# A change to a kernel

A Trainium2 kernel in Tile for eight cores. Each change is traced through the code before it is run; then its result is given, and at the end why.

## The inputs

From the reference program:

~~~python
D_MODEL = 2048
BATCH = 1
SEQ = 512
DEPTH = 1
D_MIX = D_MODEL
SSD_WIDTH = D_MIX // 2
ATT_WIDTH = D_MIX - SSD_WIDTH
SSD_HEAD_DIM = 64
SSD_HEADS = SSD_WIDTH // SSD_HEAD_DIM
SSD_GROUPS = 2
SSD_STATE = 128
SSD_CHUNK = 128
CONV_WIDTH = 4
CONV_CH = SSD_WIDTH + 2 * SSD_GROUPS * SSD_STATE
ATT_HEAD_DIM = 64
ATT_HEADS = ATT_WIDTH // ATT_HEAD_DIM
ATT_KV_HEADS = 4
ATT_GROUP = ATT_HEADS // ATT_KV_HEADS
KV_WIDTH = ATT_KV_HEADS * ATT_HEAD_DIM
CMP_BLOCK = 32
CMP_STRIDE = 16
CMP_HIDDEN = 256
SEL_BLOCK = 64
N_SELECT = 16
WINDOW = 512
Q_BLOCK = 128
N_BRANCH = 3
ROPE_THETA = 500000.0
ROPE_DIM = ATT_HEAD_DIM // 4
D_FF = -((-8 * D_MODEL) // (3 * 256)) * 256
NORM_EPS = 1e-6
NEG_INF = -1e30
FORCE_SCORE = 1e4
IN_WIDTHS = (SSD_WIDTH, CONV_CH, SSD_HEADS, ATT_WIDTH, KV_WIDTH, KV_WIDTH, KV_WIDTH, KV_WIDTH, KV_WIDTH, KV_WIDTH, ATT_HEADS * N_BRANCH)
D_IN = sum(IN_WIDTHS)
kernel_name = 'hymba_ssd_nsa_hybrid_block'
_drawn_inputs = setup_float32
def setup_float32(seed: int = 0) -> dict:
    key = jax.random.key(0)
    k = jax.random.split(key, 24)
    f32 = jnp.float32
    L = DEPTH
    def dense(kk, shape, fan_in):
        return jax.random.normal(kk, shape, f32) * fan_in ** -0.5
    def gain(kk, shape):
        return 1.0 + 0.05 * jax.random.normal(kk, shape, f32)
    dt = jnp.exp(jax.random.uniform(k[5], (L, SSD_HEADS), f32, math.log(1e-3), math.log(1e-1)))
    return {
        'x': jax.random.normal(k[0], (BATCH, SEQ, D_MODEL), f32),
        'attn_norm_w': gain(k[1], (L, D_MODEL)),
        'w_in': dense(k[2], (L, D_MODEL, D_IN), D_MODEL),
        'conv_w': dense(k[3], (L, CONV_WIDTH, CONV_CH), CONV_WIDTH),
        'conv_b': 0.01 * jax.random.normal(k[4], (L, CONV_CH), f32),
        'dt_bias': dt + jnp.log(-jnp.expm1(-dt)),
        'a_log': jnp.log(jax.random.uniform(k[6], (L, SSD_HEADS), f32, 1.0, 16.0)),
        'd_skip': 1.0 + 0.1 * jax.random.normal(k[7], (L, SSD_HEADS), f32),
        'ssd_norm_w': gain(k[8], (L, SSD_WIDTH)),
        'cmp_w1_k': dense(k[9], (L, CMP_BLOCK * ATT_HEAD_DIM, CMP_HIDDEN), CMP_BLOCK * ATT_HEAD_DIM),
        'cmp_w2_k': dense(k[10], (L, CMP_HIDDEN, ATT_HEAD_DIM), CMP_HIDDEN),
        'cmp_w1_v': dense(k[11], (L, CMP_BLOCK * ATT_HEAD_DIM, CMP_HIDDEN), CMP_BLOCK * ATT_HEAD_DIM),
        'cmp_w2_v': dense(k[12], (L, CMP_HIDDEN, ATT_HEAD_DIM), CMP_HIDDEN),
        'cmp_pe_k': 0.1 * jax.random.normal(k[13], (L, CMP_BLOCK, ATT_HEAD_DIM), f32),
        'cmp_pe_v': 0.1 * jax.random.normal(k[14], (L, CMP_BLOCK, ATT_HEAD_DIM), f32),
        'w_out': dense(k[15], (L, D_MIX, D_MODEL), D_MIX),
        'ffn_norm_w': gain(k[16], (L, D_MODEL)),
        'w_gate': dense(k[17], (L, D_MODEL, D_FF), D_MODEL),
        'w_up': dense(k[18], (L, D_MODEL, D_FF), D_MODEL),
        'w_down': dense(k[19], (L, D_FF, D_MODEL), D_FF),
        'final_norm_w': gain(k[20], (D_MODEL,)),
    }
def setup_float32(seed=0):
    import zlib
    import numpy as np
    out = dict(_drawn_inputs(seed))
    spreads = {}
    factors = {'conv_b': 6.661, 'cmp_pe_k': 33.153, 'cmp_pe_v': 3.48}
    for name, (base, spread) in spreads.items():
        noise = np.random.default_rng([zlib.crc32(name.encode()), seed]).standard_normal(out[name].shape)
        drawn = base * np.exp(spread * noise) if base else spread * noise
        out[name] = jnp.asarray(drawn.astype(out[name].dtype))
    for name, factor in factors.items():
        out[name] = (out[name] * factor).astype(out[name].dtype)
    return out
def setup_inputs():
    return {k: jnp.asarray(v).astype(jnp.bfloat16) for k, v in setup_float32(0).items()}
~~~

## The kernel

This version passes the check below. Parts that the changes do not touch are left out, as marked.

~~~python
import numpy as np
import ml_dtypes
from concourse import mybir
import concourse.bass as bass
BF = mybir.dt.bfloat16
F32 = mybir.dt.float32
ACT = mybir.ActivationFunctionType
ALU = mybir.AluOpType
AX = mybir.AxisListType
ALL = [list(range(8))]
EIGHT = ("core_a", "core_b", "hbm")
NEG = -float(2.0 ** 99)
EPS = 1e-6
EXPSET = "exp_and_others"
def input_shard_spec():
    return {
        "w_gate": (None, None, EIGHT),
        "w_up": (None, None, EIGHT),
        "w_down": (None, EIGHT, None),
        "w_out": (None, None, EIGHT),
        "dt_bias": (None, EIGHT),
        "a_log": (None, EIGHT),
        "ssd_norm_w": (None, EIGHT),
        "ffn_norm_w": (None, EIGHT),
        "final_norm_w": (EIGHT,),
    }
# ... lines 27 to 63 left out
def kernel(tc, ins, outs):
    nc = tc.nc
    V, S, G, T, SP = nc.vector, nc.scalar, nc.gpsimd, nc.tensor, nc.sync
    E = mybir.EngineType
# ... lines 68 to 74 left out
    with tc.sbuf_pool(name="ar", bufs=1) as arp, tc.sbuf_pool(name="sb", bufs=1) as sb, \
            tc.psum_pool(name="pmm", bufs=3) as pmm, \
            tc.psum_pool(name="pat", bufs=3) as pat, \
            tc.psum_pool(name="psm", bufs=1) as psm, \
            tc.psum_pool(name="pxc", bufs=1) as pxc, \
            tc.manual_schedule(engines={E.PE, E.DVE, E.Activation, E.SP}):
        def big(shape, name):
            return pmm.tile(shape, F32, name=name, tag="mm")
        def att(shape, name):
            return pat.tile(shape, F32, name=name, tag="at")
        smb = psm.tile([128, 2, 512], BF, name="smb")
        turn = [0]
        def med(shape, dt, name):
            s_ = smb[:, turn[0]]
            turn[0] ^= 1
            n = int(np.prod(shape[1:]))
            s_ = s_[:, 0:n] if dt == BF else s_.bitcast(F32)[:, 0:n]
            if len(shape) == 3:
                return s_.rearrange("p (a b) -> p a b", a=shape[1])
            if len(shape) == 4:
                return s_.rearrange("p (a b c) -> p a b c", a=shape[1], b=shape[2])
            return s_
        xcb = pxc.tile([128, 512], F32, name="xcb")
        XOFF = {"stp": 0, "rbp": 0, "vec": 256, "hidk": 320, "hidv": 384, "cpk": 472, "cpv": 256, "acp": 448, "ysq": 456, "hsp": 460, "fsp": 464}
        def xch(shape, dt, name):
            o_ = XOFF[name if name[:3] == "hid" else name[:3]]
            n = int(np.prod(shape[1:]))
            s_ = xcb[:, o_:o_ + n] if dt == F32 else xcb[:, o_:o_ + n // 2].bitcast(BF)
            if len(shape) == 3:
                return s_.rearrange("p (a b) -> p a b", a=shape[1])
            if len(shape) == 4:
                return s_.rearrange("p (a b c) -> p a b c", a=shape[1], b=shape[2])
            return s_
        def run(gen):
            for _ in gen:
                pass
        def weave(*gens):
            live = list(gens)
            while live:
                for x_ in list(live):
                    if next(x_, "end") == "end":
                        live.remove(x_)
        def seq(*gens):
            for x_ in gens:
                yield from x_
        def gate(tile, dep):
            V.tensor_copy(tile, dep)
        def collect(dsts, srcs, pats, key):
            with tc.collective(replica_groups=ALL, shared_outs=list(dsts), sems=len(dsts)) as cc:
                ns = [cc.remote_dma_broadcast_einops(d, s_, remote_sem=sm_, **{key: p_}) for d, s_, p_, sm_ in zip(dsts, srcs, pats, cc.sems)]
                for d, n, sm_ in zip(dsts, ns, cc.sems):
                    cc.wait_inc(sm_, n, acquire=[d])
        def ag(dst, src):
            collect([dst], [src], ["R p f -> S p R f"], "repeat")
        S.preload_act_table_set(EXPSET)
        idt = sb.tile([128, 128], BF, name="idt")
        rowsa = sb.tile([128, 128], BF, name="rowsa")
        V.memset(rowsa[:], 0.0)
        xq = arp.tile([128, 1024], BF, name="xq", offset=82208)
# ... lines 134 to 136 left out
        cf = sb.tile([128, cf_np.shape[1]], F32, name="cf")
        wv = ins["w_in"][0].rearrange("(k p) c -> p k c", p=128)
        wt = {}
        WOFF = {"ksw": (16416, 128), "q": (20512, 128), "bc": (24608, 128), "X": (28704, 128), "dg": (32800, 8), "v": (33056, 128), "kcvc": (37152, 128), "z": (41248, 128)}
        for nm, (o_, w_) in WOFF.items():
            wt[nm] = arp.tile([128, 16, w_], BF, name="w_" + nm, offset=o_)
        def wload(nm, parts):
            c = 0
            for st, n in parts:
                SP.dma_start(out=wt[nm][:, :, c:c + n], in_=wv[:, :, bass.ds(st, n)])
                c += n
                if nm != "ksw":
                    small()
# ... lines 150 to 157 left out
        for nm in "BCX":
            u = arp.tile([128, 515], BF, name="u" + nm, offset=125216 + 3072 + 1056 * "BCX".index(nm))
            V.memset(u[:, 0:3], 0.0)
            upad[nm] = u
        vpad = sb.tile([128, 4, 2, 2, 128], BF, name="vpad")
        vcmp = sb.tile([128, 2, 128], BF, name="vcmp")
        kcmp = sb.tile([128, 2, 31], BF, name="kcmp")
        kpad = sb.tile([128, 2, 2, 512], BF, name="kpad")
        pcz_ = [sb.tile([128, 2, 2, 128], BF, name=f"pcz{i}") for i in range(2)]
        prevp = sb.tile([128, 4, 2, 128], BF, name="prevp")
        xdtp = sb.tile([128, 2, 2, 2, 128], BF, name="xdtp")
        hidk = sb.tile([128, 2, 31], BF, name="hidk")
        hidv = sb.tile([128, 2, 128], BF, name="hidv")
        kcvc = sb.tile([128, 512], BF, name="kcvc")
        ksw = sb.tile([128, 512], BF, name="ksw")
        hO = sb.tile([128, 2, 512], F32, name="hO")
        aT5 = sb.tile([128, 256], BF, name="aT5")
        rows = sb.tile([128, 128], BF, name="rows")
        rows1 = sb.tile([128, 128], BF, name="rows1")
# ... lines 177 to 180 left out
        payA = arp.tile([128, 4, 128], BF, name="payA", offset=84256)
        payB = arp.tile([128, 257], F32, name="payB", offset=85280)
        payBb = payB[:].bitcast(BF)
        junk = arp.tile([128, 1024], BF, name="junk", offset=80160)
# ... lines 185 to 191 left out
        anwf = sb.tile([128, 8], F32, name="anwf")
        V.tensor_copy(anwf[:], p[:, 0:8])
        S.activation(junk[:], xq[:], ACT.Square, accum_out=payB[:, 256:257])
        V.tensor_tensor(out=payA[:], in0=xtp[0], in1=anwf[:, 0:4].unsqueeze(2).broadcast_to([128, 4, 128]), op=ALU.mult)
        V.tensor_tensor(out=payBb[:, 0:512].rearrange("p (k t) -> p k t", k=4), in0=xtp[1], in1=anwf[:, 4:8].unsqueeze(2).broadcast_to([128, 4, 128]), op=ALU.mult)
        xa = arp.tile([128, 8, 512], BF, name="xa", offset=0)
        xb = arp.tile([128, 8, 257], F32, name="xb", offset=8192)
        collect([xa[:], xb[:]], [payA[:].rearrange("p k t -> p (k t)"), payB[:]], ["R p f -> S p R f"] * 2, "repeat")
        xav = xa[:].rearrange("p (t c) f -> p c t f", c=2)
        xbv = xb[:].bitcast(BF).rearrange("p (t c) f -> p c t f", c=2)
        def xTv(c, kk, ts):
            if kk < 4:
                return xav[:, c, ts, kk * 128:kk * 128 + 128]
            return xbv[:, c, ts, (kk - 4) * 128:(kk - 4) * 128 + 128]
        KO = [(c, kk) for kk in range(8) for c in range(2)]
        gate(wt["q"][0:1, 0, 0:1], payBb[0:1, 0:1])
# ... lines 208 to 210 left out
        for nm, src, n in (("cwBC", cwv[:, 1024:1536].rearrange("w (s g c) -> w s g c", s=2, g=2)[:, :, bass.ds(g, 1), :].rearrange("w s o c -> w s (o c)"), 8),
                           ("cbBC", cbv[0, 1024:1536].rearrange("(s g c) -> s g c", s=2, g=2)[:, bass.ds(g, 1), :].rearrange("s o c -> s (o c)"), 2),
                           ("cwX", cwv[:, bass.ds(pid * 128, 128)], 4), ("cbX", cbv[:, bass.ds(pid * 128, 128)], 1),
                           ("pek", ins["cmp_pe_k"][0].rearrange("(t q) d -> t (q d)", q=2), 16), ("pev", ins["cmp_pe_v"][0].rearrange("(t q) d -> t (q d)", q=2), 16),
                           ("snw", ins["ssd_norm_w"][:, :], 1),
                           ("fnw", ins["ffn_norm_w"][0].rearrange("(k p) -> k p", p=128), 2),
# ... lines 217 to 222 left out
        def small(n=1):
            for _ in range(n):
                if smalls:
                    o_, i_ = smalls.pop(0)
                    SP.dma_start(out=o_, in_=i_)
        ubc = sb.tile([128, 256], BF, name="ubc")
        landBC = arp.tile([128, 8, 256], BF, name="landBC", offset=45344)
        cb = sb.tile([128, cb_np.shape[1]], BF, name="cb")
        def C(n, rows=128):
            o, w = off[n]
            return cb[0:rows, o:o + w]
        ones = C("ones")
        dtal = sb.tile([128, 4], BF, name="dtal")
        dskip = sb.tile([128, 1], BF, name="dskip")
        w1 = {}
        w2 = sb.tile([128, 2, 192], BF, name="w2")
        xo = sb.tile([128, 4, 256], BF, name="xo")
        for i, s_ in enumerate("kv"):
            w1[s_] = arp.tile([128, 16, 256], BF, name="w1" + s_, offset=55584 + 8192 * i)
        wo = arp.tile([128, 16, 256], BF, name="wo", offset=71968)
        smalls[2:2] = [(dtal[:, 0:2], ins["dt_bias"][0:1, :].broadcast_to([128, 2])), (dtal[:, 2:4], ins["a_log"][0:1, :].broadcast_to([128, 2]))]
        for h in range(2):
            smalls.append((dskip[64 * h:64 * h + 64, :], ins["d_skip"][0][bass.ds(pid * 2 + h, 1)].rearrange("(a o) -> a o", o=1).broadcast_to([64, 1])))
        wload("q", [(2576 + pid * 128, 128)])
        wload("bc", [(2048 + sel * 256 + g * 128, 128)])
        wload("dg", [(2560 + pid * 2, 2), (5136 + pid * 6, 6)])
        SP.dma_start(out=cb[:], in_=cb_d[:, :])
        small()
        wload("v", [(4368 + kvh * 64, 64), (4880 + kvh * 64, 64)])
        def loads2():
            gate(wt["X"][0:1, 0, 0:1], ubc[0:1, 0:1])
            wload("X", [(1024 + pid * 128, 128)])
            small()
            wload("kcvc", [(3600 + kvh * 64, 64), (3856 + kvh * 64, 64)])
            small()
            for i, s_ in enumerate("kv"):
                SP.dma_start(out=w1[s_][:], in_=ins["cmp_w1_" + s_][0].rearrange("(t d) c -> d t c", d=128))
                for o_ in ((0, 64) if s_ == "k" else (128,)):
                    SP.dma_start(out=w2[:, :, o_:o_ + 64], in_=ins["cmp_w2_" + s_][0].rearrange("(m p) d -> p m d", p=128))
                if s_ == "k":
                    wload("z", [(pid * 128, 128)])
            small(20)
            SP.dma_start(out=wo[:], in_=ins["w_out"][0].rearrange("(k p) c -> p k c", p=128))
            SP.dma_start(out=xo[:], in_=ins["x"][0].rearrange("(t p) d -> p t d", p=128)[:, :, bass.ds(pid * 256, 256)])
        wgu = {}
        GOFF = {("g", 0): (80160, 256), ("u", 0): (88352, 256), ("g", 256): (96544, 384), ("u", 256): (108832, 384)}
        def load_gu(lo):
            for n in "gu":
                o_, w_ = GOFF[n, lo]
                t = wgu[n, lo] = arp.tile([128, 16, w_], BF, name=f"w{n}{lo}", offset=o_)
                for kk in range(2):
                    SP.dma_start(out=t[:, 8 * kk:8 * kk + 8], in_=ins["w_gate" if n == "g" else "w_up"][0].rearrange("(k p) c -> p k c", p=128)[:, 8 * kk:8 * kk + 8, lo:lo + w_])
        def load_gu5():
            wgu[5] = arp.tile([128, 16, 128], BF, name="wgu5", offset=121120)
            gate(wgu[5][0:1, 0, 0:1], H[1]["payt"][:].bitcast(BF)[0:1, 256:257])
            for i, n in enumerate(("w_gate", "w_up")):
                SP.dma_start(out=wgu[5][:, :, 64 * i:64 * i + 64], in_=ins[n][0].rearrange("(k p) c -> p k c", p=128)[:, :, 640:704])
        def rsqrt(dst, src, n, w):
            tmp = sb.tile([128, w], F32, name="rs_tmp", tag="rs_tmp", bufs=2)
            V.tensor_scalar(out=tmp[:], in0=src, scalar1=1.0 / n, scalar2=EPS, op0=ALU.mult, op1=ALU.add)
            G.tensor_tensor(out=dst, in0=tmp[:], in1=mhalf[:, 0:w], op=ALU.pow)
        def rbcast(r, nt, nm):
            p = big([128, 512], "rbp" + nm)
            for t in range(nt):
                T.matmul(p[:, t * 128:t * 128 + 128], lhsT=r[:, t:t + 1].broadcast_to([128, 128]), rhs=identf, start=True, stop=True)
            b = sb.tile([128, nt * 128], F32, name="rb" + nm)
            V.tensor_copy(b[:], p[:, 0:nt * 128])
            return b
        def silu(dst, xh, shape, P=128):
            t = sb.tile(shape, BF, name="th", tag=f"th{shape[1]}", bufs=2)
            S.activation(t[0:P], xh, ACT.Tanh)
            V.scalar_tensor_tensor(out=dst, in0=t[0:P], scalar=1.0, in1=xh, op0=ALU.add, op1=ALU.mult)
        def proj(nm, p, ts):
            for i, (c, kk) in enumerate(KO):
                T.matmul(p, lhsT=wt[nm][:, c * 8 + kk, :], rhs=xTv(c, kk, ts), start=i == 0, stop=i == 15)
                if i % 8 == 7:
                    yield
        def flat(p):
            return p[:].rearrange("p t f -> p (t f)")
        ALLT = slice(0, 4)
        H = [dict(), dict()]
        D0 = {}
        pk = big([128, 4, 128], "pj_ksw")
        run(proj("ksw", pk[:], ALLT))
        sst = sb.tile([128, 4], F32, name="sst")
        xs = xb[:].rearrange("p (t c) f -> p t c f", c=2)
        V.tensor_tensor(out=sst[:], in0=xs[:, :, 0, 256], in1=xs[:, :, 1, 256], op=ALU.add)
        rt = sb.tile([128, 4], F32, name="rt")
        rsqrt(rt[:], sst[:], 2048, 4)
        rb = rbcast(rt, 4, "x")
        V.tensor_tensor(out=ksw[:], in0=flat(pk), in1=rb[:], op=ALU.mult)
        q = sb.tile([128, 512], BF, name="q")
        qr = sb.tile([128, 512], BF, name="qr")
        pq_ = big([128, 4, 128], "pj_q")
        run(proj("q", pq_[:], ALLT))
        V.tensor_tensor(out=q[:], in0=flat(pq_), in1=rb[:], op=ALU.mult)
        pb_ = big([128, 2, 128], "pj_bc")
        run(proj("bc", pb_[:], bass.ds((pt_ % 2) * 2, 2)))
        V.tensor_tensor(out=ubc[:], in0=flat(pb_), in1=rb[:, bass.ds((pv % 2) * 256, 256)], op=ALU.mult)
        ag(landBC[:], ubc[:])
        loads2()
        vecp = xch([128, 128], BF, "vecp1")
        T.transpose(vecp, rows1[:], ident)
        vec1 = sb.tile([128, 16], F32, name="vec1")
        V.tensor_copy(vec1[:], vecp[:, 0:16])
        bcw = vec1[:, 0:8].rearrange("p (w s) -> p s w", s=2)
        convw = {"B": bcw[:, 0], "C": bcw[:, 1], "X": vec1[:, 10:14]}
        hcb = sb.tile([128, 3], F32, name="hcb")
        V.tensor_scalar(out=hcb[:, 0:2], in0=vec1[:, 8:10], scalar1=0.5, scalar2=None, op0=ALU.mult)
        V.tensor_scalar(out=hcb[:, 2:3], in0=vec1[:, 14:15], scalar1=0.5, scalar2=None, op0=ALU.mult)
        dgs = {}
        for nm in "BCX":
            dg = arp.tile([128, 4, 128], BF, name="dg" + nm, offset=125216 + 1024 * "BCX".index(nm))
            for w in range(4):
                if nm == "X":
                    V.tensor_scalar(out=dg[:, w, :], in0=ident, scalar1=convw[nm][:, w:w + 1], scalar2=None, op0=ALU.mult)
                else:
                    S.activation(dg[:, w, :], ident, ACT.Copy, scale=convw[nm][:, w:w + 1])
            dgs[nm] = dg
        V_ = {}
        def vcol(nm):
            return V_["vec"][:, ro[nm][0]:ro[nm][0] + ro[nm][1]]
        def g_vec():
            vecp = xch([128, 128], BF, "vecp")
            T.transpose(vecp, rows[:], ident)
            V_["vec"] = sb.tile([128, 64], F32, name="vec")
            V.tensor_copy(V_["vec"][:], vecp[:, 0:64])
            yield
        tok = sb.tile([128, 4, 8], F32, name="tok")
        def g_dg():
            p = att([128, 4, 8], "dgp")
            for t in range(4):
                for i, (c, kk) in enumerate(KO):
                    T.matmul(p[:, t, :], lhsT=xTv(c, kk, t), rhs=wt["dg"][:, c * 8 + kk, :], start=i == 0, stop=i == 15)
            V.tensor_tensor(out=tok[:], in0=p[:], in1=rt[:].unsqueeze(2).broadcast_to([128, 4, 8]), op=ALU.mult)
            yield
        def g_v():
            for hf in range(2):
                p = att([128, 2, 128], f"vp{hf}")
                for t in range(2):
                    for i, (c, kk) in enumerate(KO):
                        T.matmul(p[:, t, :], lhsT=xTv(c, kk, 2 * hf + t), rhs=wt["v"][:, c * 8 + kk, :], start=i == 0, stop=i == 15)
                        if i % 8 == 7:
                            yield
                ts = slice(2 * hf, 2 * hf + 2)
                for b in range(2):
                    V.tensor_tensor(out=vpad[:, ts, b, 0, 0:64], in0=p[:, :, 64 * b:64 + 64 * b], in1=rt[:, ts].unsqueeze(2).broadcast_to([128, 2, 64]), op=ALU.mult)
                G.tensor_copy(vpad[:, ts, :, 1, 64:128], vpad[:, ts, :, 0, 0:64])
            yield
        def g_X(hf):
            c0 = 256 * hf
            p = big([128, 2, 128], f"pj_X{hf}")
            for i, (c, kk) in enumerate(KO):
                T.matmul(p[:], lhsT=wt["X"][:, c * 8 + kk, :], rhs=xTv(c, kk, slice(2 * hf, 2 * hf + 2)), start=i == 0, stop=i == 15)
                if i % 8 == 7:
                    yield
            V.tensor_tensor(out=upad["X"][:, 3 + c0:259 + c0], in0=flat(p), in1=rb[:, c0:c0 + 256], op=ALU.mult)
            yield
        def g_z():
            p = big([128, 4, 128], "pj_z")
            yield from proj("z", p[:], ALLT)
            zh = sb.tile([128, 512], BF, name="zh", tag="xh", bufs=2)
            V.scalar_tensor_tensor(out=zh[:], in0=flat(p), scalar=0.5, in1=rb[:], op0=ALU.mult, op1=ALU.mult)
            yield
            zs = sb.tile([128, 512], BF, name="zs")
            silu(zs[:], zh[:], [128, 512])
            D0["zs"] = zs
        cX = sb.tile([128, 512], BF, name="cX")
        D0["cX"] = cX
        def g_conv(nm, c0=0, n=512):
            if nm != "X":
                D0["c" + nm] = sb.tile([128, 512], BF, name=f"c{nm}")
            p = big([128, 512], f"cv{nm}{c0}")
            for w in range(4):
                T.matmul(p[:, 0:n], lhsT=dgs[nm][:, w, :], rhs=upad[nm][:, c0 + w:c0 + w + n], start=w == 0, stop=w == 3)
            yield
            hb = hcb[:, "BCX".index(nm):"BCX".index(nm) + 1]
            th = sb.tile([128, 512], BF, name="th", tag="th512", bufs=2)
            S.activation(th[:, 0:n], p[:, 0:n], ACT.Tanh, scale=0.5, bias=hb)
            xh = sb.tile([128, 512], BF, name="xh", tag="xh", bufs=2)
            V.tensor_scalar(out=xh[:, 0:n], in0=p[:, 0:n], scalar1=0.5, scalar2=hb, op0=ALU.mult, op1=ALU.add)
            yield
            V.scalar_tensor_tensor(out=D0["c" + nm][:, c0:c0 + n], in0=th[:, 0:n], scalar=1.0, in1=xh[:, 0:n], op0=ALU.add, op1=ALU.mult)
            yield
        dt = sb.tile([128, 4, 2], F32, name="dt")
        adt = sb.tile([128, 4, 2], F32, name="adt")
        gates = sb.tile([128, 4, 6], F32, name="gates")
        dskf = sb.tile([128, 1], F32, name="dskf")
        dtf = sb.tile([128, 4], F32, name="dtf")
        aex = sb.tile([128, 2], F32, name="aex")
        def dtg():
            V.tensor_copy(dtf[:], dtal[:])
            dtx = sb.tile([128, 4, 2], F32, name="dtx")
            V.tensor_tensor(out=dtx[:], in0=tok[:, :, 0:2], in1=dtf[:, 0:2].unsqueeze(1).broadcast_to([128, 4, 2]), op=ALU.add)
            dab = sb.tile([128, 4, 2], F32, name="dab")
            V.scalar_tensor_tensor(out=dab[:], in0=dtx[:], scalar=-1.0, in1=dtx[:], op0=ALU.mult, op1=ALU.max)
            S.activation(gates[:], tok[:, :, 2:8], ACT.Tanh, scale=0.5)
            S.activation(aex[:], dtf[:, 2:4], ACT.Exp)
            S.activation(dab[:], dab[:], ACT.Exp, scale=-1.0)
            S.activation(dab[:], dab[:], ACT.Ln, bias=1.0)
            S.preload_act_table_set(EXPSET)
            V.tensor_scalar(out=gates[:], in0=gates[:], scalar1=1.0, scalar2=0.5, op0=ALU.add, op1=ALU.mult)
            D0["dt"] = dtx, dab
        def dtg2():
            dtx, dab = D0["dt"]
            V.scalar_tensor_tensor(out=dt[:], in0=dtx[:], scalar=0.0, in1=dab[:], op0=ALU.max, op1=ALU.add)
            V.scalar_tensor_tensor(out=adt[:], in0=dt[:], scalar=-1.0, in1=aex[:].unsqueeze(1).broadcast_to([128, 4, 2]), op0=ALU.mult, op1=ALU.mult)
        st_prev = [None]
        def g_ssd(hf):
            c0 = 256 * hf
            BT, CT, XT = (D0["c" + n][:, c0:c0 + 256] for n in "BCX")
            ad, d_ = adt[:, 2 * hf:2 * hf + 2, :], dt[:, 2 * hf:2 * hf + 2, :]
            acp = xch([128, 2, 2], F32, f"acp{hf}")
            T.matmul(acp, lhsT=upper, rhs=ad, start=True, stop=True)
            ap = att([128, 2, 2, 128], f"abc{hf}")
            for h in range(2):
                for c in range(2):
                    T.matmul(ap[:, h, c, :], lhsT=ad[:, c, h:h + 1].broadcast_to([128, 128]), rhs=upper, start=h + c == 0, stop=False, skip_group_check=True)
            yield
            nega = sb.tile([128, 2, 2], F32, name=f"nega{hf}")
            V.tensor_scalar(out=nega[:], in0=acp[:], scalar1=-1.0, scalar2=None, op0=ALU.mult)
            ea = sb.tile([128, 2, 256], BF, name=f"ea{hf}", tag="s1k", bufs=5)
            S.activation(ea[:], ap[:].rearrange("p h c l -> p h (c l)"), ACT.Exp)
            decs = sb.tile([128, 2, 2], F32, name=f"decs{hf}")
            cdec = sb.tile([128, 2, 2], F32, name=f"cdec{hf}")
            last = ap[:, :, :, 127].rearrange("p h c -> p c h")
            V.tensor_tensor(out=decs[:], in0=last, in1=nega[:], op=ALU.add)
            V.tensor_copy(cdec[:], last)
            p = pmm.tile([128, 2, 2, 128], BF, name=f"bxt{hf}", tag="mm")
            for c in range(2):
                T.transpose(p[:, 0, c, :], BT[:, c * 128:c * 128 + 128], ident)
                T.transpose(p[:, 1, c, :], XT[:, c * 128:c * 128 + 128], ident)
            yield
            S.activation(decs[:], decs[:], ACT.Exp)
            S.activation(cdec[:], cdec[:], ACT.Exp)
            for h in range(2):
                for c in range(2):
                    T.matmul(ap[:, h, c, :], lhsT=ident, rhs=C("mkq"), start=False, stop=True, skip_group_check=True)
            btok = sb.tile([128, 2, 128], BF, name=f"btok{hf}", tag="btok")
            S.copy(btok[:], p[:, 0])
            xd_ = xdtp[:, hf]
            xdec = sb.tile([128, 2, 2, 64], BF, name=f"xdec{hf}", tag="xdec")
            for h in range(2):
                V.tensor_tensor(out=xd_[:, :, h, 64 * h:64 * h + 64], in0=p[:, 1, :, 64 * h:64 * h + 64], in1=d_[:, :, h:h + 1].broadcast_to([128, 2, 64]), op=ALU.mult)
            yield
            de = sb.tile([128, 2, 2, 128], BF, name=f"de{hf}", tag="s1k", bufs=5)
            for h in range(2):
                for c in range(2):
                    S.activation(de[:, h, c, :], ap[:, h, c, :], ACT.Exp, bias=nega[:, c, h:h + 1])
            for h in range(2):
                V.tensor_tensor(out=xdec[:, :, h, :], in0=xd_[:, :, h, 64 * h:64 * h + 64], in1=decs[:, :, h:h + 1].broadcast_to([128, 2, 64]), op=ALU.mult)
            cbp = big([128, 256], f"cbp{hf}")
            for c in range(2):
                sl = slice(c * 128, c * 128 + 128)
                T.matmul(cbp[:, sl], lhsT=BT[:, sl], rhs=CT[:, sl], start=True, stop=True)
            yield
            mt = sb.tile([128, 2, 256], BF, name=f"mt{hf}", tag="s1k", bufs=5)
            cx = sb.tile([128, 2, 256], BF, name=f"cx{hf}", tag="s1k", bufs=5)
            G.tensor_tensor(out=cx[:], in0=CT.unsqueeze(1).broadcast_to([128, 2, 256]), in1=ea[:], op=ALU.mult)
            nst = 2 if hf == 0 else 1
            stp = big([128, 2, 2, 64], f"stp{hf}")
            for c in range(nst):
                T.matmul(stp[:, c], lhsT=btok[:, c, :], rhs=xdec[:, c], start=True, stop=True)
            yield
            V.tensor_tensor(out=mt[:], in0=cbp[:].unsqueeze(1).broadcast_to([128, 2, 256]), in1=de[:].rearrange("p h c l -> p h (c l)"), op=ALU.mult)
            for c in range(nst):
                ci = 2 * hf + c
                st = sb.tile([128, 2, 64], F32, name=f"st{ci}")
                if ci == 0:
                    V.tensor_copy(st[:], stp[:, 0])
                else:
                    for h in range(2):
                        V.scalar_tensor_tensor(out=st[:, h, :], in0=st_prev[0][:, h, :], scalar=cdec[:, c, h:h + 1], in1=stp[:, c, h, :], op0=ALU.mult, op1=ALU.add)
                for h in range(2):
                    G.tensor_copy(prevp[:, ci + 1, h, 64 * h:64 * h + 64], st[:, h])
                st_prev[0] = st
            yield
            yp = att([128, 256], f"yp{hf}")
            for c in range(2):
                ci = 2 * hf + c
                sl = slice(c * 128, c * 128 + 128)
                for h in range(2):
                    T.matmul(yp[:, sl], lhsT=xd_[:, c, h, :], rhs=mt[:, h, sl], start=h == 0, stop=ci == 0 and h == 1)
                if ci:
                    for h in range(2):
                        T.matmul(yp[:, sl], lhsT=prevp[:, ci, h, :], rhs=cx[:, h, sl], start=False, stop=h == 1)
            yield
            if hf == 0:
                V.tensor_copy(dskf[:], dskip[:])
            ysk = sb.tile([128, 256], F32, name=f"ysk{hf}", tag="ysk")
            V.scalar_tensor_tensor(out=ysk[:], in0=XT, scalar=dskf[:, 0:1], in1=yp[:], op0=ALU.mult, op1=ALU.add)
            H[hf]["ysk"] = ysk
        def g_pay(hf):
            c0 = 256 * hf
            ysk = H[hf]["ysk"]
            payt = sb.tile([128, 258], F32, name=f"pay{hf}", tag="pay", bufs=2)
            H[hf]["payt"] = payt
            yz = sb.tile([128, 256], F32, name=f"yz{hf}", tag="s1k", bufs=5)
            V.tensor_tensor(out=yz[:], in0=ysk[:], in1=D0["zs"][:, c0:c0 + 256], op=ALU.mult)
            S.activation(payt[:].bitcast(BF)[:, 0:256], yz[:], ACT.Copy, scale=vcol("snw"))
            sq = sb.tile([128, 256], BF, name=f"sq{hf}", tag="sq")
            S.activation(sq[:], yz[:], ACT.Square)
            yield
            p = xch([128, 2], F32, f"ysq{hf}")
            for t in range(2):
                T.matmul(p[:, t:t + 1], lhsT=sq[:, t * 128:t * 128 + 128], rhs=ones[:, 0:1], start=True, stop=True)
            V.tensor_copy(payt[:, 256:258], p)
            yield
        def rope(keep, p, dsts):
            a = sb.tile([128, 512], BF, name="ra", tag="ra")
            b = sb.tile([128, 512], BF, name="rbb", tag="rbb")
            V.tensor_tensor(out=b[:], in0=keep[:], in1=C("cos"), op=ALU.mult)
            V.tensor_tensor(out=a[:], in0=p[:], in1=C("sin"), op=ALU.mult)
            for lo, hi, dst in dsts:
                V.tensor_tensor(out=dst, in0=a[lo:hi], in1=b[lo:hi], op=ALU.add)
        def g_qrope():
            p = att([128, 512], "rpq")
            T.matmul(p[:], lhsT=C("swap"), rhs=q[:], start=True, stop=True)
            yield
            rope(q, p, [(0, 128, qr[:])])
            yield
        def g_krope():
            p = att([128, 512], "rpk")
            T.matmul(p[:], lhsT=C("swap"), rhs=ksw[:], start=True, stop=True)
            yield
            rope(ksw, p, [(0, 64, kpad[0:64, 0, 0, :]), (64, 128, kpad[64:128, 1, 1, :])])
            S.copy(kpad[64:128, 1, 0, :], kpad[0:64, 0, 0, :])
            S.copy(kpad[0:64, 0, 1, :], kpad[64:128, 1, 1, :])
            yield
        def g_kcvc():
            p = big([128, 4, 128], "pj_kcvc")
            yield from proj("kcvc", p[:], ALLT)
            V.tensor_tensor(out=kcvc[:], in0=flat(p), in1=rb[:], op=ALU.mult)
            yield
        kps = {}
        def g_cmp():
            for i, s_ in enumerate("kv"):
                kp = kps[s_] = sb.tile([128, 16, 32], BF, name=f"kp{s_}")
                b = 64 * i
                for par in range(2):
                    for h_ in range(2):
                        src = kcvc[b:b + 64, 16 * h_:16 * h_ + 496].rearrange("p (i t q) -> p q t i", t=8, q=2)[:, par]
                        (G.tensor_copy if par != i else S.copy)(kp[64 * par:64 * par + 64, 8 * h_:8 * h_ + 8, 0:31], src)
                G.tensor_copy(kp[:, :, 31], vcol("pe" + s_))
            yield
            def mm(s_):
                p = hp[s_] = xch([128, 2, 32], F32, f"hid{s_}")
                for m in range(2):
                    for t in range(16):
                        T.matmul(p[:, m, :], lhsT=w1[s_][:, t, m * 128:m * 128 + 128], rhs=kps[s_][:, t, :], start=t == 0, stop=t == 15)
            def act(s_):
                p = hp[s_]
                pb = sb.tile([128, 2], F32, name=f"pb{s_}")
                V.tensor_copy(pb[:], p[:, :, 31])
                hh = sb.tile([128, 2, 31], BF, name=f"hh{s_}")
                for m in range(2):
                    V.tensor_scalar(out=hh[:, m, :], in0=p[:, m, 0:31], scalar1=pb[:, m:m + 1], scalar2=0.5, op0=ALU.add, op1=ALU.mult)
                th = sb.tile([128, 2, 31], BF, name=f"hth{s_}")
                S.activation(th[:], hh[:], ACT.Tanh)
                V.scalar_tensor_tensor(out=(hidk if s_ == "k" else hidv)[:, :, 0:31], in0=th[:], scalar=1.0, in1=hh[:], op0=ALU.add, op1=ALU.mult)
            def w2mm(s_):
                p = hp[s_] = xch([128, 32 if s_ == "k" else 64], F32, f"cp{s_}")
                for m in range(2):
                    if s_ == "k":
                        T.matmul(p[:, 0:31], lhsT=w2[:, m, 0:128], rhs=hidk[:, m, :], start=m == 0, stop=m == 1)
                    else:
                        T.matmul(p[:], lhsT=hidv[:, m, :], rhs=w2[:, m, 128:192], start=m == 0, stop=m == 1)
            hp = {}
            yield
            mm("k")
            yield
            act("k")
            yield
            mm("v")
            w2mm("k")
            p = hp["k"]
            for h in range(2):
                S.copy(kcmp[64 * h:64 * h + 64, h, :], p[64 * h:64 * h + 64, 0:31])
            yield
            act("v")
            yield
            w2mm("v")
            for h in range(2):
                S.copy(vcmp[:, h, 64 * h:64 * h + 64], hp["v"])
            yield
        def at_score(hf, h, b, qi):
            c0 = 256 * hf
            mx = sb.tile([128, 2], F32, name="mx", tag="mx", bufs=8)
            nm = sb.tile([128, 2], F32, name="nm", tag="nm", bufs=8)
            sm = sb.tile([128, 2], F32, name="sm", tag="sm", bufs=8)
            if b == 0:
                nk = 15 if hf == 0 else 31
                ps_ = att([128, 2, 32], f"sc{hf}{h}")
                for a in range(2):
                    p = ps_[:, a, 0:nk]
# ... lines 618 to 622 left out
                P = (ps_, nk)
            else:
                n = (2 * hf + qi + 1) * 128
                p = att([128, n], f"s{hf}{h}{b}{qi}")
                T.matmul(p[:], lhsT=qr[:, c0 + qi * 128:c0 + qi * 128 + 128], rhs=kpad[:, h, b - 1, 0:n], start=True, stop=False)
                T.matmul(p[:, n - 128:n], lhsT=ident, rhs=C("mqk"), start=False, stop=True)
                V.reduce_max(mx[:, 0:1], p[:], axis=AX.X)
                V.tensor_scalar(out=nm[:, 0:1], in0=mx[:, 0:1], scalar1=-0.125, scalar2=None, op0=ALU.mult)
                P = p
            H[hf][h, b, qi] = (P, sm, nm)
        def at_exp(hf, h, b, qi):
            P, sm, nm = H[hf][h, b, qi]
            if b == 0:
                ps_, nk = P
                for a in range(2):
                    S.activation(pcz_[hf][:, h, a, 0:nk], ps_[:, a, 0:nk], ACT.Exp, scale=0.125, bias=nm[:, a:a + 1], accum_out=sm[:, a:a + 1])
            else:
                n = (2 * hf + qi + 1) * 128
                p, P = P, sb.tile([128, 512], BF, name="pq", tag="pq", bufs=6)
                S.activation(P[:, 0:n], p[:], ACT.Exp, scale=0.125, bias=nm[:, 0:1], accum_out=sm[:, 0:1])
            H[hf][h, b, qi] = (P, sm)
        def at_scale(hf, h, b, qi):
            P, sm = H[hf][h, b, qi]
            co = sb.tile([128, 2], F32, name="co", tag="co", bufs=8)
            if b == 0:
# ... lines 648 to 651 left out
                nk = P[1]
                V.tensor_tensor(out=pcz_[hf][:, h, :, 0:nk], in0=pcz_[hf][:, h, :, 0:nk], in1=co[:].unsqueeze(2).broadcast_to([128, 2, nk]), op=ALU.mult)
            else:
                n = (2 * hf + qi + 1) * 128
                V.reciprocal(co[:, 0:1], sm[:, 0:1])
                G.tensor_scalar(out=P[:, 0:n], in0=P[:, 0:n], scalar1=co[:, 0:1], scalar2=gates[:, 2 * hf + qi, 3 * h + b:3 * h + b + 1], op0=ALU.mult, op1=ALU.mult)
        def at_trans(hf, h, b, qi):
            P, sm = H[hf][h, b, qi]
            nb = 2 if b == 0 else 2 * hf + qi + 1
            tp = med([128, nb, 128], BF, f"tp{hf}{h}{b}{qi}")
            for a in range(nb):
                T.transpose(tp[:, a, :], pcz_[hf][:, h, a, :] if b == 0 else P[:, a * 128:a * 128 + 128], ident)
            pT = sb.tile([128, 4, 128], BF, name="pT", tag="pT", bufs=4)
            S.copy(pT[:, 0:nb], tp)
            H[hf][h, b, qi] = (pT, nb)
        def at_value(hf, h, b, qi, first, last):
            if first:
                D0["oT"] = big([128, 2, 256], "oT")
            oT = D0["oT"][:, hf]
            pT, nb = H[hf][h, b, qi]
            for ki in range(nb):
                if b == 0:
                    T.matmul(oT[:, ki * 128:ki * 128 + 128], lhsT=vcmp[:, h, :], rhs=pT[:, ki, :], start=False, stop=last and ki == nb - 1, skip_group_check=True)
                else:
                    T.matmul(oT[:, qi * 128:qi * 128 + 128], lhsT=vpad[:, ki, b - 1, h, :], rhs=pT[:, ki, :], start=first and ki == 0, stop=False, skip_group_check=True)
        NC = [(h, b, qi) for h in range(2) for b in (1, 2) for qi in range(2)]
        CM = [(0, 0, 0), (1, 0, 0)]
        N1 = [(1, u) for u in NC]
        UNITS = [(0, u) for u in NC] + N1[:2] + [(0, u) for u in CM] + [None] * 7 + N1[2:] + [(1, u) for u in CM]
        def g_att():
            n = len(UNITS)
            def on(f, i, *a):
                if 0 <= i < n and UNITS[i]:
                    f(UNITS[i][0], *UNITS[i][1], *a)
            for i in range(n + 7):
                on(at_trans, i - 5)
                on(at_value, i - 7, i == 7, i == n + 6)
                on(at_exp, i - 1)
                on(at_scale, i - 3)
                on(at_score, i)
                yield
        def mixsend(hf):
            payt = H[hf]["payt"]
            V.tensor_copy(payt[:].bitcast(BF)[:, 256:512], D0["oT"][:, hf])
            H[hf]["mixA"] = arp.tile([128, 8, 258], F32, name=f"mixA{hf}", offset=24608 + 8256 * hf)
            ag(H[hf]["mixA"][:], payt[:])
        def g_wout(hf):
            c0 = hf * 256
            mixAt = H[hf]["mixA"]
            mixA = mixAt[:].bitcast(BF)
            ys = sb.tile([128, 2], F32, name=f"ys{hf}")
            V.reduce_sum(ys[:], mixAt[:, :, 256:258].rearrange("p r t -> p t r"), axis=AX.X)
            ry = sb.tile([128, 2], F32, name=f"ry{hf}")
            rsqrt(ry[:], ys[:], 1024, 2)
            p1 = big([128, 2, 256], f"hp1{hf}")
            for m in range(2):
                for k in range(8):
                    T.matmul(p1[:, m, :], lhsT=wo[:, k, m * 128:m * 128 + 128], rhs=mixA[:, k, 0:256], start=k == 0, stop=k == 7)
                    if k % 4 == 3:
                        yield
            rby = rbcast(ry, 2, f"y{hf}")
            hs = hO[:, :, c0:c0 + 256]
            V.tensor_tensor(out=hs, in0=p1[:], in1=rby[:].unsqueeze(1).broadcast_to([128, 2, 256]), op=ALU.mult)
            yield
            p2 = big([128, 2, 256], f"hp2{hf}")
            for m in range(2):
                for t in range(2):
                    T.matmul(p2[:, m, t * 128:t * 128 + 128], lhsT=xo[:, 2 * hf + t, m * 128:m * 128 + 128], rhs=ident, start=m == 0 and t == 0, stop=False, skip_group_check=True)
                for k in range(8):
                    T.matmul(p2[:, m, :], lhsT=wo[:, 8 + k, m * 128:m * 128 + 128], rhs=mixA[:, k, 256:512], start=False, stop=k == 7, skip_group_check=True)
                    if k % 4 == 3:
                        yield
            V.tensor_tensor(out=hs, in0=p2[:], in1=hs, op=ALU.add)
            yield
            pay2t = sb.tile([128, 258], F32, name=f"payh{hf}", tag="pay", bufs=2)
            H[hf]["pay2t"] = pay2t
            pay2 = pay2t[:].bitcast(BF)
            hsq = sb.tile([128, 2, 256], BF, name=f"hsq{hf}", tag="s1k", bufs=5)
            S.activation(hsq[:], hs, ACT.Square)
            for m in range(2):
                V.tensor_scalar(out=pay2[:, m * 256:m * 256 + 256], in0=hO[:, m, c0:c0 + 256], scalar1=vcol("fnw")[:, m:m + 1], scalar2=None, op0=ALU.mult)
            yield
            p = xch([128, 2], F32, f"hsp{hf}")
            for t in range(2):
                for m in range(2):
                    T.matmul(p[:, t:t + 1], lhsT=hsq[:, m, t * 128:t * 128 + 128], rhs=ones[:, 0:1], start=m == 0, stop=m == 1)
            V.tensor_copy(pay2t[:, 256:258], p)
            vAt = arp.tile([128, 8, 258], F32, name=f"vA{hf}", offset=41120 + 8256 * hf)
            ag(vAt[:], pay2t[:])
            H[hf]["vA"] = vAt
            yield
        def g_gu(hf, js):
            D = H[hf]
# ... lines 745 to 747 left out
            for j in js:
                w = 128 if j < 5 else 64
                p = big([128, 2, 256], f"gu{hf}{j}")
                if j < 5:
                    lo = 0 if j < 2 else 256
# ... lines 753 to 764 left out
                if "rbv" not in D:
                    vs_ = sb.tile([128, 2], F32, name=f"vs{hf}")
                    V.reduce_sum(vs_[:], vAt[:, :, 256:258].rearrange("p r t -> p t r"), axis=AX.X)
                    rv = sb.tile([128, 2], F32, name=f"rv{hf}")
# ... lines 769 to 771 left out
                gu_ = sb.tile([128, 2, 256], BF, name="gu_", tag="s1k", bufs=5)
# ... lines 773 to 775 left out
                sg = sb.tile([128, 256], BF, name="sg", tag="sg", bufs=2)
                silu(sg[0:w], gh[0:w], [128, 256], w)
                a = aT5 if j == 5 else arp.tile([128, 256], BF, name=f"aT{hf}{j}", offset=125216 + 512 * j)
                V.tensor_tensor(out=a[0:w], in0=sg[0:w], in1=ur[0:w], op=ALU.mult)
                aT.append(a)
        out = outs[0][0]
        PCS = [(0, 128), (128, 128), (256, 128), (384, 64), (448, 64)]
        F = {}
        def g_down(pc):
# ... lines 785 to 787 left out
            stg = arp.tile([128, 16, n], BF, name=f"stg{pc}", offset=57632 + 4096 * (pc % 2))
            mp = 512 // n
            for m2 in range(0, 16 // mp, 2):
                ps = [att([128, mp, n], f"dn{pc}_{m2}"), big([128, mp, n], f"dn{pc}_{m2 + 1}")]
                for js in (range(5), (5,)):
                    for i in range(2):
# ... lines 794 to 798 left out
                V.tensor_copy(stg[:, m2 * mp + mp:m2 * mp + 2 * mp, :], ps[1][:])
                yield
            rcv = arp.tile([128, 8, 2, n], BF, name=f"rcv{pc}", offset=65824 + 4096 * (pc % 2))
            collect([rcv[:]], [stg[:]], ["R p (S m) t -> S p R m t"], "rearrange")
            F[pc] = rcv
        def g_fin1(pc):
            t0, n = PCS[pc]
            rcv = F[pc]
            p = att([128, 2, n], f"rd{pc}")
            for r in range(8):
                T.matmul(p[:], lhsT=ident, rhs=rcv[:, r], start=r == 0, stop=r == 7)
            yield
            hfin = arp.tile([128, 2, 128], F32, name=f"hfin{pc}", offset=125216 + 2560)
            fsq = arp.tile([128, 2, 128], BF, name=f"fsq{pc}", offset=125216 + 4096)
            hfw = arp.tile([128, 2, 128], BF, name=f"hfw{pc}", offset=125216 + 3584)
            V.tensor_tensor(out=hfin[:, :, 0:n], in0=p[:], in1=hO[:, :, t0:t0 + n], op=ALU.add)
            S.activation(fsq[:, :, 0:n], hfin[:, :, 0:n], ACT.Square)
            V.tensor_tensor(out=hfw[:, :, 0:n], in0=hfin[:, :, 0:n], in1=vcol("lnw").unsqueeze(2).broadcast_to([128, 2, n]), op=ALU.mult)
            yield
            payt = arp.tile([128, 129], F32, name=f"payf{pc}", offset=125216 + 4608 + 544 * (pc % 2))
            pay = payt[:].bitcast(BF)
            p = med([128, 256], BF, f"ftp{pc}")
            for m in range(2):
                T.transpose(p[0:n, m * 128:m * 128 + 128], hfw[:, m, 0:n], ident)
            p2 = xch([128, 1], F32, f"fsp{pc}")
            for m in range(2):
                T.matmul(p2[0:n], lhsT=fsq[:, m, 0:n], rhs=ones[:, 0:1], start=m == 0, stop=m == 1)
            V.tensor_copy(pay[0:n, 0:256], p[0:n])
            V.tensor_copy(payt[0:n, 128:129], p2[0:n])
            fat = arp.tile([128, 8, 129], F32, name=f"fa{pc}", offset=24608 + 4160 * (pc % 2))
            ag(fat[0:n], payt[0:n])
            F[pc] = fat
            yield
        def g_fin2(pc):
            t0, n = PCS[pc]
            fat = F[pc]
            fa = fat[:].bitcast(BF)
            fs = sb.tile([128, 1], F32, name=f"fs{pc}")
            V.reduce_sum(fs[0:n], fat[0:n, :, 128:129].rearrange("p r t -> p t r"), axis=AX.X)
            tmp = sb.tile([128, 1], F32, name=f"ft{pc}")
            V.tensor_scalar(out=tmp[0:n], in0=fs[0:n], scalar1=1.0 / 2048, scalar2=EPS, op0=ALU.mult, op1=ALU.add)
            rf = sb.tile([128, 1], F32, name=f"rf{pc}")
            G.tensor_tensor(out=rf[0:n], in0=tmp[0:n], in1=mhalf[0:n, 0:1], op=ALU.pow)
            fin = arp.tile([128, 8, 256], BF, name=f"fin{pc}", offset=32928 + 4096 * (pc % 2))
            V.tensor_scalar(out=fin[0:n], in0=fa[0:n, :, 0:256], scalar1=rf[0:n, 0:1], scalar2=None, op0=ALU.mult)
            SP.dma_start(out=out[t0:t0 + n, :], in_=fin[0:n].rearrange("p r f -> p (r f)"))
            yield
        def idle(n):
            for _ in range(n):
                yield
        def take(gen, n):
            for _ in range(n):
                if next(gen, "end") == "end":
                    return
                yield
        run(g_dg())
        dtg()
        load_gu(0)
        load_gu(256)
        weave(g_v(), seq(g_krope(), g_qrope()))
        for nm in "BC":
            V.tensor_copy(upad[nm][:, 3:515].rearrange("p (a b) -> p a b", a=2), landBC[:, bass.ds((pv // 4) * 4 + (2 if nm == "C" else 0), 2), :])
        dtg2()
        A = g_att()
        M = seq(g_X(0), g_kcvc(), g_z())
        B = seq(idle(3), g_conv("X", 0, 256), g_ssd(0), g_pay(0))
        BC = seq(g_conv("B"), g_conv("C"))
        Cc = seq(idle(3), g_vec(), idle(2), g_cmp())
        weave(M, Cc, take(A, 19), BC, B)
        mixsend(0)
        B = seq(g_X(1), g_conv("X", 256, 256), g_ssd(1), g_pay(1))
        weave(take(A, 6), take(B, 6))
        run(g_wout(0))
        weave(A, B)
        mixsend(1)
        load_gu5()
        wd = arp.tile([128, 6, 2048], BF, name="wd", offset=0)
        V.memset(wd[64:128, 5, :], 0.0)
        for k in range(5):
            SP.dma_start(out=wd[:, k, :], in_=ins["w_down"][0][k * 128:k * 128 + 128, :])
        SP.dma_start(out=wd[0:64, 5, :], in_=ins["w_down"][0][640:704, :])
        run(g_gu(0, range(0, 2)))
        run(g_gu(0, range(2, 4)))
        weave(g_gu(0, range(4, 6)), g_wout(1))
        run(g_down(0))
        run(g_down(1))
        run(g_gu(1, range(0, 1)))
        weave(g_gu(1, range(1, 2)), g_fin1(0))
        weave(g_gu(1, range(2, 3)), g_fin1(1))
        weave(g_gu(1, range(3, 4)), g_fin2(0))
        weave(g_gu(1, range(4, 6)), g_fin2(1))
        run(g_down(2))
        run(g_down(3))
        run(g_fin1(2))
        run(g_down(4))
        run(g_fin2(2))
        run(g_fin1(3))
        run(g_fin1(4))
        run(g_fin2(3))
        run(g_fin2(4))
~~~

## The check

Each version is built for the chip and then run in the instruction-level simulator with its race detector on. The run must end, and the outputs must be finite and agree with the reference within bounds. A version can fail by a data race, a semaphore race, a deadlock, NaN or inf, wrong values, a read of memory that it has not written, or a refusal by the build. The simulator fills memory that was never written with NaN and refuses most reads of bytes that still belong to an earlier tile. Tile gives a tile its slot at its first write; tiles of one tag take their slots in the order in which the code first writes them, while other ready work may be reordered; a deadlock over slots is found when the kernel is built. The race detector takes semaphore waits and drains, with what follows from them, as order. Queue order serves between TensorE's matmuls and transposes, except in the row-tile case below; on another engine it does not order a compute instruction's write after an earlier compute instruction's read, whatever the distance. It also counts as data races, when nothing orders them, two engines on one PSUM bank and 32-partition quadrant, reads included; two matmuls from different row tiles of one tiling mode into one bank and quadrant; and two Pool instructions in which different Q7 cores both read or both write the same 16 partitions, the cores being counted from each operand's start partition. A wait on an engine's compute instruction covers its earlier compute instructions. Most reads of SBUF or PSUM bytes last written under another tensor's name are refused, padding included.

## Change 1, to the kernel above

~~~diff
--- before.py
+++ after.py
@@ -292,10 +292,10 @@
             t = sb.tile(shape, BF, name="th", tag=f"th{shape[1]}", bufs=2)
             S.activation(t[0:P], xh, ACT.Tanh)
             V.scalar_tensor_tensor(out=dst, in0=t[0:P], scalar=1.0, in1=xh, op0=ALU.add, op1=ALU.mult)
-        def proj(nm, p, ts):
+        def proj(nm, p, ts, n=8):
             for i, (c, kk) in enumerate(KO):
                 T.matmul(p, lhsT=wt[nm][:, c * 8 + kk, :], rhs=xTv(c, kk, ts), start=i == 0, stop=i == 15)
-                if i % 8 == 7:
+                if i % n == n - 1:
                     yield
         def flat(p):
             return p[:].rearrange("p t f -> p (t f)")
@@ -380,12 +380,15 @@
             yield
         def g_z():
             p = big([128, 4, 128], "pj_z")
-            yield from proj("z", p[:], ALLT)
+            yield from proj("z", p[:], ALLT, 4)
             zh = sb.tile([128, 512], BF, name="zh", tag="xh", bufs=2)
             V.scalar_tensor_tensor(out=zh[:], in0=flat(p), scalar=0.5, in1=rb[:], op0=ALU.mult, op1=ALU.mult)
             yield
             zs = sb.tile([128, 512], BF, name="zs")
-            silu(zs[:], zh[:], [128, 512])
+            zt = sb.tile([128, 512], BF, name="zt", tag="th512", bufs=2)
+            S.activation(zt[:], zh[:], ACT.Tanh)
+            G.tensor_tensor(out=zs[:], in0=zt[:], in1=zh[:], op=ALU.mult)
+            G.tensor_tensor(out=zs[:], in0=zs[:], in1=zh[:], op=ALU.add)
             D0["zs"] = zs
         cX = sb.tile([128, 512], BF, name="cX")
         D0["cX"] = cX
@@ -470,7 +473,7 @@
                 for c in range(2):
                     S.activation(de[:, h, c, :], ap[:, h, c, :], ACT.Exp, bias=nega[:, c, h:h + 1])
             for h in range(2):
-                V.tensor_tensor(out=xdec[:, :, h, :], in0=xd_[:, :, h, 64 * h:64 * h + 64], in1=decs[:, :, h:h + 1].broadcast_to([128, 2, 64]), op=ALU.mult)
+                G.tensor_tensor(out=xdec[:, :, h, :], in0=xd_[:, :, h, 64 * h:64 * h + 64], in1=decs[:, :, h:h + 1].broadcast_to([128, 2, 64]), op=ALU.mult)
             cbp = big([128, 256], f"cbp{hf}")
             for c in range(2):
                 sl = slice(c * 128, c * 128 + 128)
@@ -480,7 +483,7 @@
             cx = sb.tile([128, 2, 256], BF, name=f"cx{hf}", tag="s1k", bufs=5)
             G.tensor_tensor(out=cx[:], in0=CT.unsqueeze(1).broadcast_to([128, 2, 256]), in1=ea[:], op=ALU.mult)
             nst = 2 if hf == 0 else 1
-            stp = big([128, 2, 2, 64], f"stp{hf}")
+            stp = att([128, 2, 2, 64], f"stp{hf}")
             for c in range(nst):
                 T.matmul(stp[:, c], lhsT=btok[:, c, :], rhs=xdec[:, c], start=True, stop=True)
             yield
@@ -864,12 +867,12 @@
         B = seq(idle(3), g_conv("X", 0, 256), g_ssd(0), g_pay(0))
         BC = seq(g_conv("B"), g_conv("C"))
         Cc = seq(idle(3), g_vec(), idle(2), g_cmp())
-        weave(M, Cc, take(A, 19), BC, B)
+        weave(M, Cc, BC, B, take(A, 19))
         mixsend(0)
         B = seq(g_X(1), g_conv("X", 256, 256), g_ssd(1), g_pay(1))
-        weave(take(A, 6), take(B, 6))
+        weave(take(B, 10), take(A, 8))
         run(g_wout(0))
-        weave(A, B)
+        weave(B, A)
         mixsend(1)
         load_gu5()
         wd = arp.tile([128, 6, 2048], BF, name="wd", offset=0)
~~~

### Trace

1. The hunks in order.
   - `proj` gains `n=8`: yield spacing only.
   - `g_z` passes 4, so `pj_z` (tag `mm`) lives longer. The `silu` call becomes `zt` (tag `th512`), one ScalarE Tanh and two Pool ops into `zs`.
   - `xdec` moves from V to G.
   - `stp` moves from tag `mm` to tag `at` (PSUM, 3 banks each).
   - The first weave puts `take(A, 19)` last. The second becomes `take(B, 10), take(A, 8)`, from `take(A, 6), take(B, 6)`. The third becomes `weave(B, A)`.

2. `proj`: the default 8 keeps the old yields at i=7 and 15. With 4, the yields come at i=3, 7, 11, 15. The matmul group is the same: start at i=0, stop at 15, in a bank of its own. Nothing changes but the round count.

3. `g_z` arithmetic: zt*zh + zh equals (zt+1)*zh. The product is rounded to BF once more, an absolute error of about 2^-9 of |zh|, which is of the size of the bf16 noise elsewhere. Are the operands legal for Pool? `zt`, `zh`, `zs` are all `sb` tiles, not PSUM, which the Trainium skill says GpSimd cannot reach. All start at partition 0, so each Q7 core keeps its own 16 partitions and the in-place second op reads what the same core wrote. `zt` has the shape of the other `th512` tiles, [128, 512] BF. `zs` is fully written before `yz` reads it.

4. `xdec` on G: `xd_` is a slice of `xdtp`, `decs` is an SBUF F32 tile filled by V and then Exp, and `xdec` is SBUF. All start at partition 0. The writers (V for `xd_`, ScalarE for `decs`) are other engines, so Tile waits on them. PE then waits on G for `stp`. Legal and ordered.

5. First weave, tag `mm`, 3 slots, rounds from 0. M: `pj_X0` 0-2, `pj_kcvc` 3-5, `pj_z` 6-10. BC: `cvB` 0-1, `cvC` 3-4. B: `cvX` 3-4, `bxt0` 7-8, `cbp0` 9-11. A: `oT` from round 7 on. Round 3 has `pj_kcvc`, `cvC`, `cvX`: three. Round 7 has `pj_z`, `bxt0`, `oT`: three. Round 9 has `pj_z`, `oT`, `cbp0`: three. Round 10 frees `pj_z` first. Never four, so the longer `pj_z` fits.

6. First weave, tag `at`, 3 slots. A score tile of round i is read by `at_exp` in round i+1, before score i+1 is written. `abc0` lives 6-9, `stp0` 10-11, `yp0` 12-13. With one score carried in, the greatest count is two, plus nothing else. The move of `stp` fits.

7. Does A as the last generator read anything too early? `kcmp` is written by Cc in round 10 (`idle(3)`, `g_vec`, `idle(2)`, then the fifth step of `g_cmp`). Unit 10 is the first b==0 unit and is scored in round 10, after Cc. `vcmp` comes in round 12 and its first use is `at_value` of unit 10 in round 17. `zs` is set in round 11 and `g_pay(0)` reads it in round 13. Closed.

8. `mixsend(0)`: A has done steps 0-18, so `at_value` has reached unit 11. Units 0-7, 10 and 11 are all of hf 0; `oT[:, 0]` is complete. `oT` itself stays live for hf 1, until `mixsend(1)`.

9. Second weave: where does B stand after ten steps? `g_X(1)` yields three times (steps 0-2), `g_conv("X", 256, 256)` three times (3-5). `g_ssd(1)`: step 6 writes `abc1`, step 7 writes `bxt1`, step 8 reads `bxt1` (`btok`, `xd_`), step 9 runs `de`, `xdec`, then `cbp = big([128, 256], f"cbp{hf}")` and its matmuls, and yields. B is suspended there. The reader of `cbp1` is `V.tensor_tensor(out=mt[:], in0=cbp[:]...`, step 11, which is now behind `run(g_wout(0))`. Under the old `take(B, 6)` B stopped after the conv, with no `mm` tile open.

10. Does `g_wout(0)` fit with `cbp1` open? Slots of `mm` on entry: `oT`, `cbp1`; one is free.
    - `p1 = big([128, 2, 256], f"hp1{hf}")` is written by 16 matmuls: the third slot.
    - `rby = rbcast(ry, 2, f"y{hf}")` calls `p = big([128, 512], "rbp" + nm)`: a fourth tile.
    - `p1` is released by `V.tensor_tensor(out=hs, in0=p1[:], in1=rby[:]...)`, which needs `rby`, copied from that fourth tile.
    - `oT` is released after the last `at_value` and `mixsend(1)`, later in the code.
    - `cbp1` is released by `mt`, later in the code.
    So no slot frees before the `rbp` matmul runs.

11. Could `mt` for hf 1 run early and free `cbp1`? DVE is among the engines of `tc.manual_schedule`, so its code order holds: `mt` stands behind `V.tensor_copy(b[:], p[:, 0:nt * 128])`, which waits for `rbp`. Even apart from that, `mt` has tag `s1k`, and `hsq` of `g_wout(0)` is an `s1k` tile that the code writes first. Tiles of one tag are first written in code order, and `hsq` squares `hs`, which needs `rby`. The cycle holds either way: `rbp` waits for a slot, the slot waits for `mt` (or `p1`'s reader, or `oT`'s), and each of these waits for `rbp`.

12. Remaining places. During `g_wout(0)` the score of unit 26 keeps one `at` slot and `abc1` is already read by `de`; `g_wout` takes no `at` tile. `weave(B, A)` then writes `stp1` and `yp1` with room to spare. The hidden lines of `at_score`, `at_scale`, `g_gu` and `g_down` do not bear on the `mm` count at `g_wout(0)`, whose body is printed whole.

13. Weighing: the Pool moves, the `stp` move and the first weave all close. The new `take(B, 10)` leaves `cbp1` holding one of three `mm` banks across a function that itself needs two beside `oT`. That is a slot cycle independent of timing, met when the kernel is built. The forecast is a deadlock over the `mm` slots at `rbpy0`.

Verdict before the run: it deadlocks (chance of passing: 4 in 100).

### Result

The version deadlocked.

~~~text
concourse.bass_interp.DeadlockException: Deadlock detected!
Tile rbpy0_1247 (needed by I-1248, InstMatmult from kernel.py::287) is waiting for a slot of tag 'mm' of pool 'pmm' (bufs=3); all of that tag's slots are held by cbp1_1221, hp10_1230, oT_730.
If the tiles on a line above must be live at the same time, raise bufs= for their tag or give some of them another tag.
Core 0, ins I-1249, InstMatmult from kernel.py::287 deadlocked waiting for instruction I-1248, InstMatmult from kernel.py::287 to start in instruction I-1249
Core 0, ins I-1251, InstTensorCopy from kernel.py::289 deadlocked waiting for instruction I-1249, InstMatmult from kernel.py::287 to complete in instruction I-1251
Core 0, ins I-1251, InstTensorCopy from kernel.py::289 deadlocked waiting for instruction I-1248, InstMatmult from kernel.py::287 to complete in instruction I-1251
Core 0, ins I-1252, InstTensorTensor from kernel.py::717 deadlocked waiting for instruction I-1251, InstTensorCopy from kernel.py::289 to complete in instruction I-1252
Core 0, ins I-1254, InstMatmult from kernel.py::722 deadlocked waiting for instruction I-1248, InstMatmult from kernel.py::287 to start in instruction I-1254
Core 0, ins I-1254, InstMatmult from kernel.py::722 deadlocked waiting for instruction I-1249, InstMatmult from kernel.py::287 to start in instruction I-1254
Core 0, ins I-1255, InstMatmult from kernel.py::722 deadlocked waiting for instruction I-1254, InstMatmult from kernel.py::722 to start in instruction I-1255
Core 0, ins I-1256, InstMatmult from kernel.py::724 deadlocked waiting for instruction I-1248, InstMatmult from kernel.py::287 to start in instruction I-1256
Core 0, ins I-1256, InstMatmult from kernel.py::724 deadlocked waiting for instruction I-1254, InstMatmul
~~~

## Trying a fix

Steps 9 to 11 found this fault: tile rbpy0_1247, wanted by I-1248 (line 287), finds the three `mm` slots held by cbp1_1221, hp10_1230 and oT_730. `take(B, 10)` set it off. B must pause after step 8, before `cbp1`; nine steps still do more than the old six.

~~~diff
--- before.py
+++ after.py
@@ -871,5 +871,5 @@
         mixsend(0)
         B = seq(g_X(1), g_conv("X", 256, 256), g_ssd(1), g_pay(1))
-        weave(take(B, 10), take(A, 8))
+        weave(take(B, 9), take(A, 8))
         run(g_wout(0))
         weave(B, A)
~~~

After nine steps `bxt1` has its readers in the code, so `g_wout(0)` starts with only `oT` on `mm`; `hp10` and `rbpy0` make three. `abc1` and the score of unit 26 wait on `at`, which `g_wout(0)` does not use. Later `cbp1` joins `oT` alone, and `s1k` reaches at most five. The remaining risk is the moved Pool work, whose operands all start at partition 0, or a fault the deadlock hid. Chance of passing: 87 in 100.

The patched version passed the check.

The run confirms that no slot cycle is left and that the rest of the change, tested only together, passes; the patched version was not run on a chip. The patch cures the fault. It gives up `de`, `xdec` and `cbp1` ahead of `run(g_wout(0))`. "B must pause after step 8" is too strong: a stop after step 11, once `mt` has read `cbp1`, would also leave only `oT` held.

## Why change 1 failed

The rule comes from the message and the check's slot rule: a tile waits at its first write for a free slot of its tag, and a slot cannot come free before that write when its last reader, or an instruction which that reader must follow, itself waits for the write. A reader that merely comes later in the code is not enough for that. Here `mt`, which reads `cbp1`, must follow `V.tensor_copy(b[:], p[:, 0:nt * 128])` on DVE, an engine that `tc.manual_schedule` keeps in order, and that copy reads `rbpy0`. `g_wout(0)` needs two slots beside `oT`. Before the change `take(B, 6)` stopped B right after the conv, with none of its `mm` tiles unread.

On a chip. The build stops while the instructions are being ordered, so no program exists and nothing reaches a chip.

The trace in hindsight. The forecast was right. Steps 9 and 10 decided it: the suspended `cbp1`, then the count of slots inside `g_wout(0)`.

Step 6 holds: `rpq`, `vp1` and the like are read before this weave, and within it at most two tiles of tag `at` are open. Step 12 holds in "the score of unit 26": with 19 and then 8 steps, A has run steps 0 to 26, and that unit was scored last.

The pass of the patched version settles the Pool moves, `stp` under tag `at` and the first weave, taken together, for the simulator. Step 12 set left-out lines aside and did not need them.

To carry over. When a change moves the point at which a suspended generator stops, list the tiles that it and any other suspended generator then hold unread and add them, per tag, to the most that the code run before it resumes needs at once.
